# A change to a kernel

A Trainium2 kernel in Tile for eight cores. Each change is traced through the code before it is run; then its result is given, and at the end why.

## The inputs

From the reference program:

~~~python
D_MODEL = 2048
BATCH = 1
SEQ = 512
DEPTH = 2
CHUNK = 64
EPS = 1e-6
NEG = -1e30
CONV_K = 4
HD_A = 128
W_A = D_MODEL // 2
H_A = W_A // HD_A
LOOKBACK = 8
BAND = (LOOKBACK + 1) * CHUNK
REL_MAX = 256
H_B = 4
W_B = D_MODEL // 2
HD_B = W_B // H_B
FORGET_BIAS = 3.0
W_C = D_MODEL // 2
N_BLK_C = 8
BLK_C = W_C // N_BLK_C
C_RG = 8.0
HD_D = 128
W_D = D_MODEL // 2
H_D = W_D // HD_D
EV_SIZES = (W_A, W_A, W_A, W_A, W_B, W_B, W_B, W_B, W_B, 2 * H_B)
OD_SIZES = (W_C, W_C, W_D, W_D, W_D, W_D, H_D, H_D)
EV_IN = sum(EV_SIZES)
OD_IN = sum(OD_SIZES)
W_EV = W_A + W_B
W_OD = W_C + W_D
N_EVEN = (DEPTH + 1) // 2
N_ODD = DEPTH // 2
kernel_name = "hybrid_chunkattn_mlstm_rglru_gdn"
~~~

The reference program's inputs, by name, type and shape, before any split over the cores:

~~~text
x: bfloat16 [1, 512, 2048]
ev_norm: bfloat16 [1, 2048]
ev_w_in: bfloat16 [1, 2048, 9224]
ev_if_bias: bfloat16 [1, 8]
ev_qn_gain: bfloat16 [1, 128]
ev_kn_gain: bfloat16 [1, 128]
ev_rel_bias: bfloat16 [1, 8, 513]
ev_w_out: bfloat16 [1, 2048, 2048]
od_norm: bfloat16 [1, 2048]
od_w_in: bfloat16 [1, 2048, 6160]
od_conv_c_w: bfloat16 [1, 4, 1024]
od_conv_c_b: bfloat16 [1, 1024]
od_gate_w: bfloat16 [1, 8, 128, 256]
od_gate_b: bfloat16 [1, 2048]
od_lambda: bfloat16 [1, 1024]
od_conv_d_w: bfloat16 [1, 4, 3072]
od_a_log: bfloat16 [1, 8]
od_dt_bias: bfloat16 [1, 8]
od_onorm: bfloat16 [1, 128]
od_w_out: bfloat16 [1, 2048, 2048]
~~~

## The kernel

This version passes the check below. Parts that the changes do not touch are left out, as marked.

~~~python
import math
import ml_dtypes
import numpy as np
import concourse.bass as bass
from concourse import mybir
F32 = mybir.dt.float32
BF = mybir.dt.bfloat16
HF = mybir.dt.float16
ACT = mybir.ActivationFunctionType
OP = mybir.AluOpType
AX = mybir.AxisListType
ALL = ("core_a", "core_b", "hbm")
GROUPS = [list(range(8))]
S = 512
D = 2048
EPS = 1e-6
NEG = -1e30
BLOCKS = [(0, 256), (256, 256)]
def input_shard_spec():
    return {
        "ev_rel_bias": (None, ALL, None),
        "ev_w_out": (None, None, ALL),
# ... lines 23 to 31 left out
def _tables():
    i = np.arange(128)
    s, t = i[:, None], i[None, :]
    tabs = [
        (s == t),
        np.ones((128, 128)),
        (s <= t),
        (s + t == 127),
        np.where(s <= t, 0.0, NEG),
        np.where(t < s, 0.0, NEG),
    ]
    strip = np.zeros((128, 512))
    q, c = i[:, None], np.arange(512)[None, :]
    strip[(c >= 448) & (q < 64)] = NEG
    tabs.append(strip)
    for l in range(7):
        b = 1 << l
# ... lines 49 to 54 left out
def kernel(tc, ins, outs):
    nc = tc.nc
    V, A, G, T = nc.vector, nc.scalar, nc.gpsimd, nc.tensor
    out = outs[0]
    x = ins["x"]
    w1 = ins["ev_w_in"]
    w2 = ins["od_w_in"]
    import contextlib
    with contextlib.ExitStack() as es:
        P = es.enter_context(tc.tile_pool(name="pers", bufs=1))
        l1 = contextlib.ExitStack()
        PJ = es.enter_context(tc.tile_pool(name="pj", bufs=2, space=bass.MemoryType.PSUM))
        PSL = [l1.enter_context(tc.tile_pool(name="pa1", bufs=3, space=bass.MemoryType.PSUM)),
               l1.enter_context(tc.tile_pool(name="pb1", bufs=3, space=bass.MemoryType.PSUM))]
        cur = {"P": l1.enter_context(tc.tile_pool(name="l1p", bufs=1)), "W": l1.enter_context(tc.tile_pool(name="l1w", bufs=2))}
        shared = {"w2f": "xt", "wo2": "wqb", "w2z": "wq"}
        layer1 = {"zrow", "qln", "wka", "wkb", "wv", "wza", "wob", "wzb", "xT", "qhT", "khT", "va", "vb", "kbT", "qbT", "sza", "szb", "Mbc",
                  "strip", "dgx0", "dgx1", "dgx2", "dgx3", "xs", "vecs", "gcols", "gcol", "att0", "att1", "mls0", "mls1"}
        single = {"junk", "junk2", "rel_row", "relq", "rqT"}
        def pers(name, shape, dt=BF):
            pool = cur["P"] if name in layer1 else P
            return pool.tile(shape, dt, name=name, tag=shared.get(name, name))
        def wk(tag, shape, dt=BF, bufs=None):
            return cur["W"].tile(shape, dt, name=tag, tag=tag, bufs=1 if tag in single else bufs)
        def pj():
            return PJ.tile([128, 512], F32, name="pjt", tag="pjt")
        def pa(dt=F32):
            return PSL[0].tile([128, 512 if dt == F32 else 1024], dt, name="pat", tag="pat")
        def pb(dt=F32):
            return PSL[1].tile([128, 512 if dt == F32 else 1024], dt, name="pbt", tag="pbt")
        sp = nc.sync.partition_id()
        gp_ = nc.gpsimd.partition_id()
        A.preload_act_table_set("natural_log_exp_and_others")
        def const_col(name, val, n=1):
            t = pers(name, [128, n], F32)
            V.memset(t[:], val)
            return t
        c_eps = const_col("c_eps", EPS)
        c_lnq = const_col("c_lnq", -0.5 * math.log(128.0))
        c_one = const_col("c_one", 1.0)
        zrow = pers("zrow", [128, S], F32)
        V.memset(zrow[:], 0.0)
        tabs_np = _tables()
        tabs_d = nc.inline_tensor(tabs_np, name="tabs")
        ntab = tabs_np.shape[1]
        tabs = pers("tabs", [128, ntab])
        nc.sync.dma_start(out=tabs[:, 0:256], in_=tabs_d[:, 0:256])
        NV = 25
        gcols = pers("gcols", [16, 128])
        vecs = pers("vecs", [NV, 128])
        nc.scalar.dma_start(out=gcols[:], in_=ins["ev_norm"][0].rearrange("(k p) -> k p", p=128))
        rel_d = nc.dram_tensor("rel_scratch", [1, 768], BF)
        nc.gpsimd.dma_start(out=rel_d[:, 0:513], in_=ins["ev_rel_bias"][0])
        nc.gpsimd.dma_start(out=rel_d[:, 513:768].rearrange("a (c o) -> a c o", o=1), in_=ins["ev_rel_bias"][0, 0:1, 512:513].unsqueeze(1).to_broadcast([1, 255, 1]))
        sc_row = pers("sc_row", [1, 32])
        nc.gpsimd.dma_start(out=vecs[2:3, :], in_=ins["ev_qn_gain"][:, :])
        nc.gpsimd.dma_start(out=vecs[3:4, :], in_=ins["ev_kn_gain"][:, :])
        nc.gpsimd.dma_start(out=sc_row[0:1, 0:8], in_=ins["ev_if_bias"][0:1, :])
        nc.gpsimd.dma_start(out=sc_row[0:1, 8:9], in_=ins["od_a_log"][0:1, 0:1])
        nc.gpsimd.dma_start(out=sc_row[0:1, 9:10], in_=ins["od_dt_bias"][0:1, 0:1])
        relq = wk("relq", [128, 512])
        nc.gpsimd.dma_start(out=relq[:], in_=bass.AP(rel_d, 129, [[1, 128], [1, 512]]))
        eye = np.eye(8)
        hot_np = np.concatenate([np.repeat(np.eye(4), 2, axis=0), eye], axis=1)
        hot_d = nc.inline_tensor(hot_np.astype(ml_dtypes.bfloat16), name="onehot")
        nc.gpsimd.dma_start(out=sc_row[0:1, 10:22], in_=hot_d[bass.ds(gp_, 1), :])
        nc.gpsimd.dma_start(out=vecs[0:2, :], in_=ins["od_norm"][0].rearrange("(k p) -> k p", p=128))
        nc.gpsimd.dma_start(out=vecs[4:8, :], in_=ins["od_conv_c_w"][0])
        nc.gpsimd.dma_start(out=vecs[8:9, :], in_=ins["od_conv_c_b"][:, :])
        nc.gpsimd.dma_start(out=vecs[9:10, :], in_=ins["od_gate_b"][0:1, bass.ds(gp_ * 128, 128)])
        nc.gpsimd.dma_start(out=vecs[10:11, :], in_=ins["od_gate_b"][0:1, bass.ds(gp_ * 128 + 1024, 128)])
        nc.gpsimd.dma_start(out=vecs[11:12, :], in_=ins["od_lambda"][:, :])
        for g in range(3):
            nc.gpsimd.dma_start(out=vecs[12 + 4 * g:16 + 4 * g, :], in_=ins["od_conv_d_w"][0, :, bass.ds(gp_ * 128 + 1024 * g, 128)])
        nc.gpsimd.dma_start(out=vecs[24:25, :], in_=ins["od_onorm"][:, :])
        xt = pers("xt", [128, 4, D])
        xv = x[0].rearrange("(n p) d -> p n d", p=128)
        for n in range(4):
            eng = nc.sync if n % 2 == 0 else nc.scalar
            eng.dma_start(out=xt[:, n, :], in_=xv[:, n, :])
        def wload(eng, pid, dst, src, c0, n):
            eng.dma_start(out=dst, in_=src[0, :, bass.ds(c0, n)].rearrange("(k p) c -> p k c", p=128))
        wq = pers("wq", [128, 16, 128])
        wka = pers("wka", [128, 16, 128])
        wv = pers("wv", [128, 16, 264])
        wza = pers("wza", [128, 16, 128])
        wqb = pers("wqb", [128, 16, 256])
        wkb = pers("wkb", [128, 16, 256])
        wob = pers("wob", [128, 16, 128])
        wzb = pers("wzb", [128, 16, 128])
        h2 = sp // 2
        wload(nc.sync, sp, wq[:], w1, sp * 128, 128)
        wload(nc.sync, sp, wka[:], w1, sp * 128 + 1024, 128)
        wload(nc.sync, sp, wv[:, :, 0:128], w1, sp * 128 + 2048, 128)
        wload(nc.sync, sp, wv[:, :, 128:256], w1, sp * 128 + 6144, 128)
        nc.sync.dma_start(out=wv[:, :, 256:264], in_=w1[0, :, 9216:9224].rearrange("(k p) c -> p k c", p=128))
        nc.sync.dma_start(out=tabs[:, 256:1280], in_=tabs_d[:, 256:1280])
        wload(nc.sync, sp, wqb[:], w1, h2 * 256 + 4096, 256)
        wload(nc.sync, sp, wkb[:], w1, h2 * 256 + 5120, 256)
        wload(nc.sync, sp, wza[:], w1, sp * 128 + 3072, 128)
        wload(nc.sync, sp, wob[:], w1, sp * 128 + 7168, 128)
        wload(nc.sync, sp, wzb[:], w1, sp * 128 + 8192, 128)
        xs = pers("xs", [128, 4, 256])
        nc.sync.dma_start(out=xs[:], in_=x[0, :, bass.ds(sp * 256, 256)].rearrange("(n p) c -> p n c", p=128))
        wo1 = pers("wo1", [128, 16, 256])
        nc.sync.dma_start(out=wo1[:], in_=ins["ev_w_out"][0].rearrange("(k p) c -> p k c", p=128))
        w2f = pers("w2f", [128, 16, 5, 128])
        w2z = pers("w2z", [128, 16, 144])
# ... lines 163 to 165 left out
        wload(nc.sync, sp, w2z[:, :, 0:128], w2, sp * 128 + 5120, 128)
        for j, c0 in ((2, 3072), (1, 2048), (3, 4096), (4, 1024)):
            wload(nc.sync, sp, w2f[:, :, j, :], w2, sp * 128 + c0, 128)
        gw = pers("gw", [128, 256])
        nc.sync.dma_start(out=gw[:], in_=ins["od_gate_w"][0, 0])
        wo2 = pers("wo2", [128, 16, 256])
        nc.sync.dma_start(out=wo2[:], in_=ins["od_w_out"][0].rearrange("(k p) c -> p k c", p=128))
        ident = tabs[:, 0:128]
        ones = tabs[:, 128:256]
        J = tabs[:, 384:512]
        m_incl = tabs[:, 512:640]
        m_str = tabs[:, 640:768]
        stripm = tabs[:, 768:1280]
        lvT = [tabs[:, 1280 + 128 * l:1408 + 128 * l] for l in range(7)]
        lv0 = tabs[:, 1280 + 896:1280 + 1024]
        identf = pers("identf", [128, 128], F32)
        onesf = pers("onesf", [128, 128], F32)
        Uf = pers("Uf", [128, 128], F32)
        V.tensor_copy(identf[:], ident)
        V.tensor_copy(onesf[:], ones)
        pv = pa(BF)
        T.transpose(pv[:, 0:16], gcols[:], ident[0:16, 0:16])
        gcol = pers("gcol", [128, 16], F32)
        V.tensor_copy(gcol[:], pv[:, 0:16])
        vc = pers("vc", [128, NV], F32)
        def col(j):
            return vc[:, j - 16:j - 15]
        def rsqrt_cols(name, ss, n, inv):
            r = wk(name, [128, 4], F32)
            A.activation(r[:, 0:n], ss, ACT.Ln, scale=inv, bias=c_eps[:])
            A.activation(r[:, 0:n], r[:, 0:n], ACT.Exp, scale=-0.5)
            return r
        def bcast_cols(dst_psum, cols, n):
            for i in range(n):
                dg = wk("dgf", [128, 128], F32)
                V.tensor_scalar(dg[:], identf[:], cols[:, i:i + 1], None, OP.mult)
                T.matmul(dst_psum[:, i * 128:(i + 1) * 128], lhsT=onesf[:], rhs=dg[:], start=True, stop=True)
        xT = pers("xT", [128, 16, S], HF)
        ssx = pers("ssx", [128, 8], F32)
        ssa = pers("ssa", [128, 4], F32)
        dgx = []
        XA = 1088
        for n in range(4):
            junk = wk("junk", [128, XA])
            A.activation(junk[:], xt[:, n, 0:XA], ACT.Square, accum_out=ssx[:, 2 * n:2 * n + 1])
            junk2 = wk("junk2", [128, D - XA])
            V.tensor_tensor_reduce(junk2[:], xt[:, n, XA:D], xt[:, n, XA:D], 1.0, 0.0, OP.mult, OP.add, ssx[:, 2 * n + 1:2 * n + 2])
            V.tensor_tensor(ssa[:, n:n + 1], ssx[:, 2 * n:2 * n + 1], ssx[:, 2 * n + 1:2 * n + 2], OP.add)
            r = rsqrt_cols("rx", ssa[:, n:n + 1], 1, 1.0 / D)
            dg = pers("dgx%d" % n, [128, 128], HF)
            V.tensor_scalar(dg[:], ident, r[:, 0:1], None, OP.mult)
            dgx.append(dg)
        for k in range(16):
            pt = pa() if k % 2 == 0 else pb()
            for n in range(4):
                T.matmul(pt[:, n * 128:(n + 1) * 128], lhsT=xt[:, n, k * 128:(k + 1) * 128], rhs=dgx[n][:], start=True, stop=True)
            if k % 2 == 0:
                V.tensor_scalar(xT[:, k, :], pt[:], gcol[:, k:k + 1], None, OP.mult)
            else:
                A.activation(xT[:, k, :], pt[:], ACT.Copy, scale=gcol[:, k:k + 1])
        khT = pers("khT", [128, S], HF)
        va = pers("va", [128, 4, 128])
        vb = pers("vb", [128, 4, 129])
# ... lines 229 to 236 left out
        V.memset(hal[:, :, 0:3], 0.0)
        hst = pers("hst", [128, S], F32)
        sbf = [pers("sbf%d" % i, [128, 128]) for i in range(5)]
        def sig_ln(z, n, tag, dt=F32, split=True):
            e = wk(tag, [128, n], F32)
            A.activation(e[:], z, ACT.Exp, scale=-1.0)
            A.activation(e[:], e[:], ACT.Ln, bias=c_one[:])
            return e
        def silu_into(dst, z, n, tag):
            e = sig_ln(z, n, tag)
            A.activation(e[:], e[:], ACT.Exp, scale=-1.0)
            V.tensor_tensor(dst, z, e[:], OP.mult)
        def proj(wt, sel, src, t0, nt):
            p = pj()
            for k in range(16):
                T.matmul(p[:, 0:nt], lhsT=sel(wt, k), rhs=src(k), start=(k == 0), stop=(k == 15))
            return p
        qhT = pers("qhT", [128, S], HF)
        qbT = pers("qbT", [128, 2, S])
        gc = pers("gc", [128, 2, 4], F32)
        ysend = [pers("ysend%d" % b, [128, 2, BLOCKS[b][1]]) for b in range(len(BLOCKS))]
        att = [pers("att%d" % b, [128, BLOCKS[b][1]], F32) for b in range(len(BLOCKS))]
        mls = [pers("mls%d" % b, [128, BLOCKS[b][1]], F32) for b in range(len(BLOCKS))]
        full = lambda k: xT[:, k, :]
        pv = pb(BF)
        T.transpose(pv[:, 0:NV], vecs[:], ident[0:NV, 0:NV])
        V.tensor_copy(vc[:], pv[:, 0:NV])
        psc = pb()
        T.matmul(psc[:, 0:22], lhsT=ones[0:1, :], rhs=sc_row[0:1, 0:22], start=True, stop=True)
        scb = pers("scb", [128, 22], F32)
        V.tensor_copy(scb[:], psc[:, 0:22])
        nexpal = pers("nexpal", [128, 1], F32)
        A.activation(nexpal[:], scb[:, 8:9], ACT.Exp)
        V.tensor_scalar(nexpal[:], nexpal[:], -1.0, None, OP.mult)
        gqs = pers("gqs", [128, 1], F32)
        V.tensor_scalar(gqs[:], col(18), 128.0 ** -0.5, None, OP.mult)
        def qk_norm(wt, dst, gain):
            p = proj(wt, lambda w, k: w[:, k, :], full, 0, S)
            sq = wk("qsq", [128, S])
            A.activation(sq[:], p[:], ACT.Square)
            p2 = pb()
            T.matmul(p2[:], lhsT=ones, rhs=sq[:], start=True, stop=True)
            lg = wk("qln", [128, S], F32)
            A.activation(lg[:], p2[:], ACT.Ln, scale=1.0 / 128, bias=c_eps[:])
            A.activation(lg[:], lg[:], ACT.Exp, scale=-0.5)
            V.scalar_tensor_tensor(dst, p[:], gain, lg[:], OP.mult, OP.mult)
        qk_norm(wq, qhT[:], gqs[:])
        qk_norm(wka, khT[:], col(19))
        for ti in range(4):
            p = pj()
            for k in range(16):
                T.matmul(p[:, 0:264], lhsT=xT[:, k, ti * 128:(ti + 1) * 128], rhs=wv[:, k, :], start=(k == 0), stop=(k == 15))
            A.copy(va[:, ti, :], p[:, 0:128])
            V.tensor_copy(vb[:, ti, 0:128], p[:, 128:256])
            hs = wk("hs", [128, 2, 4], F32)
            V.tensor_tensor(hs[:], p[:, 256:264].rearrange("p (a h) -> p a h", a=2), scb[:, 0:8].rearrange("p (a h) -> p a h", a=2), OP.add)
            V.tensor_tensor(hs[:], hs[:], scb[:, 10:14].unsqueeze(1).to_broadcast([128, 2, 4]), OP.mult)
            V.tensor_reduce(gc[:, :, ti], hs[:], AX.X, OP.add)
        V.tensor_copy(Uf[:], tabs[:, 256:384])
        li, lp = gc[:, 0, :], gc[:, 1, :]
        ab = wk("gab", [128, 3, 4], F32)
        V.scalar_tensor_tensor(ab[:, 0, :], lp, -1.0, lp, OP.mult, OP.max)
        A.activation(ab[:, 1, :], ab[:, 0, :], ACT.Exp, scale=-1.0)
        A.activation(ab[:, 2, :], ab[:, 1, :], ACT.Ln, bias=c_one[:])
        V.scalar_tensor_tensor(lfc[:], lp, 0.0, ab[:, 2, :], OP.min, OP.subtract)
        pF = pb()
        for ti in range(4):
            T.matmul(pF[:, ti:ti + 1], lhsT=Uf[:], rhs=lfc[:, ti:ti + 1], start=True, stop=(ti == 0))
            for j in range(ti):
                T.matmul(pF[:, ti:ti + 1], lhsT=onesf[:], rhs=lfc[:, j:j + 1], start=False, stop=(j == ti - 1))
        V.tensor_copy(fcol[:], pF[:, 0:4])
        V.tensor_tensor(acol[:], li, fcol[:], OP.subtract)
        pac = pb()
        bcast_cols(pac, acol, 4)
        V.tensor_tensor_scan(Mbc[:], pac[:], zrow[:], 0.0, OP.max, OP.add)
        Md = wk("Md", [128, S], F32, bufs=1)
        for i in range(4):
            G.tensor_tensor(Md[:, i * 128:(i + 1) * 128], Mbc[:, i * 128:(i + 1) * 128], m_incl, OP.subtract)
        pM = pb()
        mcol = pers("mcol", [128, 4], F32)
        for i in range(4):
            T.matmul(pM[:, i:i + 1], lhsT=Mbc[0:1, i * 128:(i + 1) * 128], rhs=onesf[0:1, 0:1], start=True, stop=True)
        V.tensor_tensor(mcol[:], pM[:, 0:4], fcol[:], OP.add)
        A.activation(mcol[:], mcol[:], ACT.Exp, scale=-1.0)
        strip = pers("strip", [128, 512])
        ptq = pb(BF)
        for j in range(4):
            T.transpose(ptq[:, j * 128:(j + 1) * 128], relq[:, j * 128:(j + 1) * 128], ident)
        rqT = wk("rqT", [128, 512])
        V.tensor_copy(rqT[:], ptq[:, 0:512])
        pst = pb()
        for j in range(4):
            jj = 3 - j
            T.matmul(pst[:, j * 128:(j + 1) * 128], lhsT=rqT[:, jj * 128:(jj + 1) * 128], rhs=J, start=True, stop=True)
        V.tensor_tensor(strip[:], pst[:], stripm, OP.add)
        lam = col(27)
        sl = pers("sl", [128, 4], F32)
        V.scalar_tensor_tensor(sl[:, 0:1], lam, -1.0, lam, OP.mult, OP.max)
        A.activation(sl[:, 1:2], sl[:, 0:1], ACT.Exp, scale=-1.0)
        A.activation(sl[:, 2:3], sl[:, 1:2], ACT.Ln, bias=c_one[:])
        V.tensor_scalar(sl[:, 3:4], lam, -1.0, 0.0, OP.mult, OP.max)
        u4 = pers("u4", [128, 1], F32)
        n4 = pers("n4", [128, 1], F32)
        V.tensor_tensor(u4[:], sl[:, 2:3], sl[:, 3:4], OP.add)
        V.tensor_scalar(u4[:], u4[:], 8.0, None, OP.mult)
        V.tensor_scalar(n4[:], u4[:], -1.0, None, OP.mult)
        n8 = pers("n8", [128, 1], F32)
        V.tensor_scalar(n8[:], u4[:], -2.0, None, OP.mult)
        dgw = pers("dgw", [128, 16, 128])
        for g in range(4):
            for j in range(4):
                src = 20 + j if g == 0 else 28 + 4 * (g - 1) + j
                V.tensor_scalar(dgw[:, g * 4 + j, :], ident, col(src), None, OP.mult)
        def attention(ti):
            b, i = ti // 2, ti % 2
            nk = (ti + 1) * 128
            psx = pa()
            T.matmul(psx[:, 0:nk], lhsT=qhT[:, ti * 128:(ti + 1) * 128], rhs=khT[:, 0:nk], start=True, stop=False)
            T.matmul(psx[:, 0:nk], lhsT=ident, rhs=strip[:, 512 - nk:512], start=False, stop=True)
            mx = wk("mx", [128, 3], F32)
            V.tensor_reduce(mx[:, 0:1], psx[:, 0:nk], AX.X, OP.max, negate=True)
            pe = wk("pe", [128, 512], HF)
            A.activation(pe[:, 0:nk], psx[:, 0:nk], ACT.Exp, bias=mx[:, 0:1], accum_out=mx[:, 1:2])
            V.reciprocal(mx[:, 2:3], mx[:, 1:2])
            dg = wk("dgs", [128, 128], HF)
            V.tensor_scalar(dg[:], ident, mx[:, 2:3], None, OP.mult)
            pt = pa()
            for j in range(ti + 1):
                T.matmul(pt[:, j * 128:(j + 1) * 128], lhsT=pe[:, j * 128:(j + 1) * 128], rhs=dg[:], start=True, stop=True)
            pT = wk("pT", [128, 512], HF)
            A.copy(pT[:, 0:nk], pt[:, 0:nk])
            po = pa()
            for j in range(ti + 1):
                T.matmul(po[:, 0:128], lhsT=va[:, j, :], rhs=pT[:, j * 128:(j + 1) * 128], start=(j == 0), stop=(j == ti))
            V.tensor_copy(att[b][:, i * 128:(i + 1) * 128], po[:, 0:128])
        def mlstm(b):
            t0, nt = BLOCKS[b]
            nq = nt // 128
            i0 = t0 // 128
            PTs = []
            for j in range(i0 + nq):
                tb = max(0, j * 128 - t0)
                n = nt - tb
                pS = pb()
                for c in range(2):
                    T.matmul(pS[:, 0:n], lhsT=kbT[:, c, j * 128:(j + 1) * 128], rhs=qbT[:, c, t0 + tb:t0 + nt], start=(c == 0), stop=(c == 1))
                Wt = wk("Wt", [128, nt], F32)
                if j >= i0:
                    A.activation(Wt[:, 0:128], Md[:, t0 + tb:t0 + tb + 128], ACT.Exp, scale=-1.0, bias=acol[:, j:j + 1])
                    if n > 128:
                        A.activation(Wt[:, 128:n], Mbc[:, t0 + tb + 128:t0 + nt], ACT.Exp, scale=-1.0, bias=acol[:, j:j + 1])
                else:
                    A.activation(Wt[:, 0:n], Mbc[:, t0 + tb:t0 + nt], ACT.Exp, scale=-1.0, bias=acol[:, j:j + 1])
                PT = wk("PT", [128, nt], bufs=4)
                V.scalar_tensor_tensor(PT[:, 0:n], pS[:, 0:n], 1.0 / 16, Wt[:, 0:n], OP.mult, OP.mult)
                PTs.append((tb, PT))
            phT = pb()
            for i in range(nq):
                ti = i0 + i
                pn = pb()
                for j in range(ti + 1):
                    tb, PT = PTs[j]
                    T.matmul(pn[:, 0:129], lhsT=PT[:, i * 128 - tb:(i + 1) * 128 - tb], rhs=vb[:, j, :], start=(j == 0), stop=(j == ti))
                dn = wk("dn", [128, 2], F32)
                A.activation(dn[:, 0:1], pn[:, 128:129], ACT.Abs)
                V.tensor_tensor(dn[:, 0:1], dn[:, 0:1], mcol[:, ti:ti + 1], OP.max)
                V.reciprocal(dn[:, 1:2], dn[:, 0:1])
                dg = wk("dgm", [128, 128])
                V.tensor_scalar(dg[:], ident, dn[:, 1:2], None, OP.mult)
                nm = wk("nm", [128, 128])
                A.copy(nm[:], pn[:, 0:128])
                T.matmul(phT[:, i * 128:(i + 1) * 128], lhsT=nm[:], rhs=dg[:], start=True, stop=True)
            V.tensor_copy(mls[b][:], phT[:, 0:nt])
        def gates1(b):
            t0, nt = BLOCKS[b]
            src = lambda k: xT[:, k, t0:t0 + nt]
            def zpre(wt, tag):
                p = proj(wt, lambda w, k: w[:, k, :], src, t0, nt)
                z = wk(tag, [128, nt], F32)
                V.tensor_scalar(z[:], p[:, 0:nt], -44.0, None, OP.max)
                return z
            za = zpre(wza, "z0")
            ea = sig_ln(za[:], nt, "z1")
            A.activation(ea[:], ea[:], ACT.Exp, scale=-1.0)
            V.tensor_tensor(za[:], za[:], att[b][:], OP.mult)
            V.tensor_tensor(ysend[b][:, 0, :], za[:], ea[:], OP.mult)
            ob = zpre(wob, "z2")
            eo = sig_ln(ob[:], nt, "z3")
            zb = zpre(wzb, "z4")
            ez = sig_ln(zb[:], nt, "z5")
            V.tensor_tensor(zb[:], zb[:], mls[b][:], OP.mult)
            V.tensor_tensor(eo[:], eo[:], ez[:], OP.add)
            A.activation(eo[:], eo[:], ACT.Exp, scale=-1.0)
            V.tensor_tensor(ysend[b][:, 1, :], zb[:], eo[:], OP.mult)
        for ti in range(4):
            attention(ti)
        for c in range(2):
            p = proj(wqb, lambda w, k: w[:, k, c * 128:(c + 1) * 128], full, 0, S)
            A.copy(qbT[:, c, :], p[:])
        for c in range(2):
            p = proj(wkb, lambda w, k: w[:, k, c * 128:(c + 1) * 128], full, 0, S)
            V.tensor_copy(kbT[:, c, :], p[:])
        mlstm(0)
        mlstm(1)
        def gather(name, src, free, pool, tag, bufs=1):
            dst = pool.tile([128, 8] + free, src.dtype, name=name, tag=tag, bufs=bufs)
            letters = "abc"[:len(free)]
            pat = "R p " + " ".join(letters) + " -> S p R " + " ".join(letters)
            with tc.collective(replica_groups=GROUPS, shared_outs=[dst[:]], sems=1) as cc:
                (recv,) = cc.sems
                inc = cc.remote_dma_broadcast_einops(dst[:], src, remote_sem=recv, repeat=pat)
                cc.wait_inc(recv, inc, acquire=[dst[:]])
            return dst
        def mid(b, yall):
            t0, nt = BLOCKS[b]
            nq = nt // 128
            i0 = t0 // 128
            xsend = pers("xsend%d" % b, [128, 2, nt])
            sqs = []
            for mt in range(2):
                p = pj()
                for i in range(nq):
                    T.matmul(p[:, i * 128:(i + 1) * 128], lhsT=xs[:, i0 + i, mt * 128:(mt + 1) * 128], rhs=ident, start=(i == 0), stop=False)
                for w in range(2):
                    for r in range(8):
                        T.matmul(p[:, 0:nt], lhsT=wo1[:, w * 8 + r, mt * 128:(mt + 1) * 128], rhs=yall[:, r, w, :], start=False, stop=(w == 1 and r == 7))
                V.tensor_scalar(xsend[:, mt, :], p[:, 0:nt], col(16 + mt), None, OP.mult)
                sq = wk("x1sq", [128, nt])
                A.activation(sq[:], p[:, 0:nt], ACT.Square)
                A.copy(x1T[:, mt, t0:t0 + nt], p[:, 0:nt])
                sqs.append(sq)
            pss = pb()
            for i in range(nq):
                for mt in range(2):
                    T.matmul(pss[:, i:i + 1], lhsT=sqs[mt][:, i * 128:(i + 1) * 128], rhs=ones[:, 0:1], start=(mt == 0), stop=(mt == 1))
            sss = pers("sss%d" % b, [128, nq], F32)
            V.tensor_copy(sss[:], pss[:, 0:nq])
# ... lines 474 to 482 left out
        cur["W"] = es.enter_context(tc.tile_pool(name="l2w", bufs=1))
        cur["P"] = cur["W"]
        Q = [es.enter_context(tc.tile_pool(name="qa", bufs=3, space=bass.MemoryType.PSUM)),
             es.enter_context(tc.tile_pool(name="qb", bufs=3, space=bass.MemoryType.PSUM))]
        y2g = [pers("y2g%d" % t, [128, 128]) for t in range(4)]
        y2r = [pers("y2r%d" % b, [128, BLOCKS[b][1]]) for b in range(2)]
        class Odd:
            def __init__(self, b, xall, sall):
                self.b, self.xall, self.sall = b, xall, sall
                self.t0, self.nt = BLOCKS[b]
                self.nq = self.nt // 128
                self.i0 = self.t0 // 128
            def wk(self, tag, shape, dt=BF, bufs=None):
                return wk("%s_%d" % (tag, self.b), shape, dt, bufs)
            def ps(self, dt=F32):
                return Q[self.b].tile([128, 256 if dt == F32 else 512], dt, name="q", tag="q")
            def pj(self):
                return pj()
            def silu(self, pc, name):
                nt = self.nt
                z = self.wk("cz", [128, nt], F32, 2)
                V.tensor_scalar(z[:], pc, -44.0, None, OP.max)
                e = self.wk("cze", [128, nt], F32, 2)
                A.activation(e[:], z[:], ACT.Exp, scale=-1.0)
                A.activation(e[:], e[:], ACT.Ln, bias=c_one[:])
                A.activation(e[:], e[:], ACT.Exp, scale=-1.0)
                r = self.wk(name, [128, nt])
                V.tensor_tensor(r[:], z[:], e[:], OP.mult)
                return r
            def project(self, g):
                xall = self.xall
                return proj(w2f, lambda w, k: w[:, k, g, :], lambda k: xall[:, k // 2, k % 2, :], self.t0, self.nt)
            def conv(self, g, pc):
                t0, nt = self.t0, self.nt
                p = self.project(g)
                V.tensor_tensor(hal[:, g, 3 + t0:3 + t0 + nt], p[:, 0:nt], self.R2[:], OP.mult)
                for j in range(4):
                    T.matmul(pc[:, 0:nt], lhsT=dgw[:, g * 4 + j, :], rhs=hal[:, g, t0 + j:t0 + j + nt], start=(j == 0), stop=(j == 3))
                return pc[:, 0:nt]
            def head(self):
                nq, nt, wk, xall = self.nq, self.nt, self.wk, self.xall
                ss2 = wk("ss2", [128, 4], F32)
                V.tensor_reduce(ss2[:, 0:nq], self.sall[:].rearrange("p r q -> p q r"), AX.X, OP.add)
                r2 = rsqrt_cols("r2_%d" % self.b, ss2[:, 0:nq], nq, 1.0 / D)
                prb = self.ps()
# ... lines 528 to 533 left out
                for i in range(nq):
# ... lines 535 to 537 left out
                    hs = wk("hs", [128, 2, 8], F32)
                    V.tensor_tensor(hs[:], p[:, 128:144].rearrange("p (a h) -> p a h", a=2), scb[:, 14:22].unsqueeze(1).to_broadcast([128, 2, 8]), OP.mult)
                    V.tensor_reduce(ac[:, 0:2, i], hs[:], AX.X, OP.add)
                    zr = wk("zr%d" % i, [128, 128], F32)
                    V.tensor_scalar(zr[:], p[:, 0:128], r2[:, i:i + 1], -44.0, OP.mult, OP.max)
                    silu_into(zs[:, i, :], zr[:], 128, "zre%d_%d" % (i, self.b))
                V.tensor_tensor(ac[:, 0:2, 0:nq], ac[:, 0:2, 0:nq], r2[:, 0:nq].unsqueeze(1).to_broadcast([128, 2, nq]), OP.mult)
                V.tensor_scalar(ac[:, 0, :], ac[:, 0, :], scb[:, 9:10], None, OP.add)
                apre = ac[:, 0, :]
                V.scalar_tensor_tensor(ac[:, 2, :], apre, -1.0, apre, OP.mult, OP.max)
                V.tensor_scalar(ac[:, 3, :], ac[:, 1, :], -44.0, None, OP.max)
                A.activation(ac[:, 2:4, :], ac[:, 2:4, :], ACT.Exp, scale=-1.0)
                A.activation(ac[:, 2:4, :], ac[:, 2:4, :], ACT.Ln, bias=c_one[:])
                self.beta = beta = wk("beta", [128, 4, nq], F32)
                A.activation(beta[:, 0, :], ac[:, 3, :], ACT.Exp, scale=-1.0)
                V.scalar_tensor_tensor(ac[:, 5, :], apre, 0.0, ac[:, 2, :], OP.max, OP.add)
                V.tensor_scalar(ac[:, 6, :], ac[:, 5, :], nexpal[:], None, OP.mult)
                pd = self.ps()
                T.matmul(pd[:, 0:nq], lhsT=Uf[:], rhs=ac[:, 6, :], start=True, stop=True)
                T.matmul(pd[:, nq:2 * nq], lhsT=onesf[:], rhs=ac[:, 6, :], start=True, stop=True)
                self.dc = dc = wk("dc", [128, 6, nq], F32)
                V.tensor_copy(dc[:, 0:2, :], pd[:, 0:2 * nq].rearrange("p (a q) -> p a q", a=2))
                dec, dl = dc[:, 0, :], dc[:, 1, :]
                V.tensor_scalar(dc[:, 2, :], dec, -1.0, None, OP.mult)
                V.tensor_tensor(dc[:, 3, :], dl, dec, OP.subtract)
                A.activation(dc[:, 3, :], dc[:, 3, :], ACT.Exp)
                A.activation(dc[:, 4, :], dl, ACT.Exp)
                A.activation(dc[:, 5, :], dec, ACT.Exp)
                V.tensor_tensor(beta[:, 2, :], beta[:, 0, :], dc[:, 5, :], OP.mult)
                pdb = self.ps()
# ... lines 568 to 572 left out
                for i in range(nq):
                    cs = slice(i * 128, (i + 1) * 128)
                    V.scalar_tensor_tensor(m2[:, cs], pdb[:, cs], -1.0, m_str, OP.mult, OP.add)
                    A.activation(gm[:, cs], m2[:, cs], ACT.Exp, bias=dc[:, 0, i:i + 1])
                self.E = wk("E", [128, nt])
                A.activation(self.E[:], pdb[:, 0:nt], ACT.Exp)
                for i in range(nq):
                    cs = slice(i * 128, (i + 1) * 128)
                    V.tensor_tensor(m1[:, cs], pdb[:, cs], m_incl, OP.add)
                    A.activation(gT[:, cs], m1[:, cs], ACT.Exp, bias=dc[:, 2, i:i + 1])
                self.kT = self.l2(k2, 0.0, "kT")
                pG = self.ps()
                for i in range(nq):
                    cs = slice(i * 128, (i + 1) * 128)
                    T.matmul(pG[:, cs], lhsT=self.kT[:, cs], rhs=self.kT[:, cs], start=True, stop=True)
                self.Am = wk("Am", [128, nt])
                for i in range(nq):
                    cs = slice(i * 128, (i + 1) * 128)
                    V.scalar_tensor_tensor(self.Am[:, cs], pG[:, cs], beta[:, 0, i:i + 1], gm[:, cs], OP.mult, OP.mult)
                pA = self.ps(BF)
                for i in range(nq):
                    cs = slice(i * 128, (i + 1) * 128)
                    T.transpose(pA[:, cs], self.Am[:, cs], ident)
                self.AT = wk("AT", [128, nt])
                V.tensor_copy(self.AT[:], pA[:, 0:nt])
            def l2(self, src, bias, name):
                nt = self.nt
                sq = self.wk(name + "sq", [128, nt])
                V.tensor_tensor(sq[:], src[:], src[:], OP.mult)
                p2 = self.ps()
                T.matmul(p2[:, 0:nt], lhsT=ones, rhs=sq[:], start=True, stop=True)
                lg = self.wk(name + "ln", [128, nt], F32)
                A.activation(lg[:], p2[:, 0:nt], ACT.Ln, bias=c_eps[:])
                A.activation(lg[:], lg[:], ACT.Exp, scale=-0.5, bias=bias)
                d = self.wk(name, [128, nt])
                V.tensor_tensor(d[:], src[:], lg[:], OP.mult)
                return d
            def inverse(self):
                nq, nt, wk = self.nq, self.nt, self.wk
                Am, AT = self.Am, self.AT
                def rep_(m):
                    return m.unsqueeze(1).to_broadcast([128, nq, 128])
                def v3(t):
                    return t[:].rearrange("p (q c) -> p q c", q=nq)
                Tm = wk("Tm", [128, nt], bufs=2)
                TT = wk("TT", [128, nt], bufs=2)
                t_ = wk("tm0", [128, nt])
                V.tensor_tensor(v3(t_), v3(Am), rep_(lv0), OP.mult)
                V.tensor_tensor(v3(Tm), rep_(ident), v3(t_), OP.subtract)
                t_ = wk("tm1", [128, nt])
                V.tensor_tensor(v3(t_), v3(AT), rep_(lvT[0]), OP.mult)
                V.tensor_tensor(v3(TT), rep_(ident), v3(t_), OP.subtract)
                for l in range(1, 7):
                    B = wk("Bl", [128, nt], bufs=3)
                    V.tensor_tensor(v3(B), v3(AT), rep_(lvT[l]), OP.mult)
                    pY = self.ps()
                    for i in range(nq):
                        cs = slice(i * 128, (i + 1) * 128)
                        T.matmul(pY[:, cs], lhsT=B[:, cs], rhs=Tm[:, cs], start=True, stop=True)
                    Y = wk("Y", [128, nt], bufs=2)
                    A.copy(Y[:], pY[:, 0:nt])
                    p2 = self.ps()
                    if l < 6:
                        p1 = self.ps()
                        for i in range(nq):
                            cs = slice(i * 128, (i + 1) * 128)
                            T.matmul(p1[:, cs], lhsT=TT[:, cs], rhs=Y[:, cs], start=True, stop=True)
                    for i in range(nq):
                        cs = slice(i * 128, (i + 1) * 128)
                        T.matmul(p2[:, cs], lhsT=Y[:, cs], rhs=TT[:, cs], start=True, stop=True)
                    if l < 6:
                        Tn = wk("Tm", [128, nt], bufs=2)
# ... lines 645 to 648 left out
                    TT = Tn
                self.TT = TT
            def rest(self):
# ... lines 652 to 657 left out
                G.tensor_tensor(self.qd[:], qT[:], self.E[:], OP.mult)
                pk = self.ps(BF)
                for i in range(nq):
                    T.transpose(pk[:, i * 128:(i + 1) * 128], kT[:, i * 128:(i + 1) * 128], ident)
                self.kb = kb = wk("kb", [128, nt])
                self.kd = kd = wk("kd", [128, nt])
                for i in range(nq):
                    cs = slice(i * 128, (i + 1) * 128)
                    A.activation(kb[:, cs], pk[:, cs], ACT.Copy, scale=beta[:, 2, i:i + 1])
                    A.activation(kd[:, cs], pk[:, cs], ACT.Copy, scale=dc[:, 3, i:i + 1])
                pv_ = self.ps(BF)
                for i in range(nq):
                    T.transpose(pv_[:, i * 128:(i + 1) * 128], v2[:, i * 128:(i + 1) * 128], ident)
                self.vbt = vbt = wk("vbt", [128, nt])
                for i in range(nq):
                    cs = slice(i * 128, (i + 1) * 128)
                    A.activation(vbt[:, cs], pv_[:, cs], ACT.Copy, scale=beta[:, 0, i:i + 1])
                pH = self.ps()
                for i in range(nq):
                    cs = slice(i * 128, (i + 1) * 128)
                    T.matmul(pH[:, cs], lhsT=kT[:, cs], rhs=qT[:, cs], start=True, stop=True)
                self.QK = wk("QK", [128, nt])
                V.tensor_tensor(self.QK[:], pH[:, 0:nt], self.gT[:], OP.mult)
# ... lines 681 to 738 left out
                def gate(j, tag):
                    e = wk(tag, [128, nt], F32)
                    V.tensor_scalar(e[:], pp[:, j * nt:(j + 1) * nt], col(25 + j), -44.0, OP.add, OP.max)
                    A.activation(e[:], e[:], ACT.Exp, scale=-1.0)
                    A.activation(e[:], e[:], ACT.Ln, bias=c_one[:])
                    A.activation(e[:], e[:], ACT.Exp, scale=-1.0)
                    return e
# ... lines 746 to 802 left out
        for ti in range(4):
            final(ti, yr[ti // 2], yg[ti])
~~~

## The check

Each version is built for the chip and then run in the instruction-level simulator with its race detector on. The run must end, and the outputs must be finite and agree with the reference within bounds. A version can fail by a data race, a semaphore race, a deadlock, NaN or inf, wrong values, a read of memory that it has not written, or a refusal by the build. The simulator fills memory that was never written with NaN and refuses most reads of bytes that still belong to an earlier tile. Tile gives a tile its slot at its first write; tiles of one tag take their slots in the order in which the code first writes them, while other ready work may be reordered; a deadlock over slots is found when the kernel is built. The race detector takes semaphore waits and drains, with what follows from them, as order. Queue order serves between TensorE's matmuls and transposes, except in the row-tile case below; on another engine it does not order a compute instruction's write after an earlier compute instruction's read, whatever the distance. It also counts as data races, when nothing orders them, two engines on one PSUM bank and 32-partition quadrant, reads included; two matmuls from different row tiles of one tiling mode into one bank and quadrant; and two Pool instructions in which different Q7 cores both read or both write the same 16 partitions, the cores being counted from each operand's start partition. A wait on an engine's compute instruction covers its earlier compute instructions. Most reads of SBUF or PSUM bytes last written under another tensor's name are refused, padding included.

## Change 1, to the kernel above

~~~diff
--- before.py
+++ after.py
@@ -102,13 +102,15 @@
         NV = 25
         gcols = pers("gcols", [16, 128])
         vecs = pers("vecs", [NV, 128])
+        V.memset(vecs[:], 0.0)
         nc.scalar.dma_start(out=gcols[:], in_=ins["ev_norm"][0].rearrange("(k p) -> k p", p=128))
         rel_d = nc.dram_tensor("rel_scratch", [1, 768], BF)
         nc.gpsimd.dma_start(out=rel_d[:, 0:513], in_=ins["ev_rel_bias"][0])
         nc.gpsimd.dma_start(out=rel_d[:, 513:768].rearrange("a (c o) -> a c o", o=1), in_=ins["ev_rel_bias"][0, 0:1, 512:513].unsqueeze(1).to_broadcast([1, 255, 1]))
         sc_row = pers("sc_row", [1, 32])
-        nc.gpsimd.dma_start(out=vecs[2:3, :], in_=ins["ev_qn_gain"][:, :])
-        nc.gpsimd.dma_start(out=vecs[3:4, :], in_=ins["ev_kn_gain"][:, :])
+        qkg = pers("qkg", [128, 2])
+        nc.gpsimd.dma_start(out=qkg[:, 0:1], in_=ins["ev_qn_gain"].rearrange("a p -> p a"))
+        nc.gpsimd.dma_start(out=qkg[:, 1:2], in_=ins["ev_kn_gain"].rearrange("a p -> p a"))
         nc.gpsimd.dma_start(out=sc_row[0:1, 0:8], in_=ins["ev_if_bias"][0:1, :])
         nc.gpsimd.dma_start(out=sc_row[0:1, 8:9], in_=ins["od_a_log"][0:1, 0:1])
         nc.gpsimd.dma_start(out=sc_row[0:1, 9:10], in_=ins["od_dt_bias"][0:1, 0:1])
@@ -133,7 +135,8 @@
             eng = nc.sync if n % 2 == 0 else nc.scalar
             eng.dma_start(out=xt[:, n, :], in_=xv[:, n, :])
         def wload(eng, pid, dst, src, c0, n):
-            eng.dma_start(out=dst, in_=src[0, :, bass.ds(c0, n)].rearrange("(k p) c -> p k c", p=128))
+            for h in range(4):
+                eng.dma_start(out=dst[:, 4 * h:4 * h + 4, :], in_=src[0, 512 * h:512 * h + 512, bass.ds(c0, n)].rearrange("(k p) c -> p k c", p=128))
         wq = pers("wq", [128, 16, 128])
         wka = pers("wka", [128, 16, 128])
         wv = pers("wv", [128, 16, 264])
@@ -258,18 +261,9 @@
         att = [pers("att%d" % b, [128, BLOCKS[b][1]], F32) for b in range(len(BLOCKS))]
         mls = [pers("mls%d" % b, [128, BLOCKS[b][1]], F32) for b in range(len(BLOCKS))]
         full = lambda k: xT[:, k, :]
-        pv = pb(BF)
-        T.transpose(pv[:, 0:NV], vecs[:], ident[0:NV, 0:NV])
-        V.tensor_copy(vc[:], pv[:, 0:NV])
-        psc = pb()
-        T.matmul(psc[:, 0:22], lhsT=ones[0:1, :], rhs=sc_row[0:1, 0:22], start=True, stop=True)
-        scb = pers("scb", [128, 22], F32)
-        V.tensor_copy(scb[:], psc[:, 0:22])
-        nexpal = pers("nexpal", [128, 1], F32)
-        A.activation(nexpal[:], scb[:, 8:9], ACT.Exp)
-        V.tensor_scalar(nexpal[:], nexpal[:], -1.0, None, OP.mult)
-        gqs = pers("gqs", [128, 1], F32)
-        V.tensor_scalar(gqs[:], col(18), 128.0 ** -0.5, None, OP.mult)
+        gqk = pers("gqk", [128, 2], F32)
+        V.tensor_scalar(gqk[:, 0:1], qkg[:, 0:1], 128.0 ** -0.5, None, OP.mult)
+        V.tensor_copy(gqk[:, 1:2], qkg[:, 1:2])
         def qk_norm(wt, dst, gain):
             p = proj(wt, lambda w, k: w[:, k, :], full, 0, S)
             sq = wk("qsq", [128, S])
@@ -280,8 +274,15 @@
             A.activation(lg[:], p2[:], ACT.Ln, scale=1.0 / 128, bias=c_eps[:])
             A.activation(lg[:], lg[:], ACT.Exp, scale=-0.5)
             V.scalar_tensor_tensor(dst, p[:], gain, lg[:], OP.mult, OP.mult)
-        qk_norm(wq, qhT[:], gqs[:])
-        qk_norm(wka, khT[:], col(19))
+        qk_norm(wq, qhT[:], gqk[:, 0:1])
+        qk_norm(wka, khT[:], gqk[:, 1:2])
+        psc = pb()
+        T.matmul(psc[:, 0:22], lhsT=ones[0:1, :], rhs=sc_row[0:1, 0:22], start=True, stop=True)
+        scb = pers("scb", [128, 22], F32)
+        V.tensor_copy(scb[:], psc[:, 0:22])
+        nexpal = pers("nexpal", [128, 1], F32)
+        A.activation(nexpal[:], scb[:, 8:9], ACT.Exp)
+        V.tensor_scalar(nexpal[:], nexpal[:], -1.0, None, OP.mult)
         for ti in range(4):
             p = pj()
             for k in range(16):
@@ -318,35 +319,6 @@
             T.matmul(pM[:, i:i + 1], lhsT=Mbc[0:1, i * 128:(i + 1) * 128], rhs=onesf[0:1, 0:1], start=True, stop=True)
         V.tensor_tensor(mcol[:], pM[:, 0:4], fcol[:], OP.add)
         A.activation(mcol[:], mcol[:], ACT.Exp, scale=-1.0)
-        strip = pers("strip", [128, 512])
-        ptq = pb(BF)
-        for j in range(4):
-            T.transpose(ptq[:, j * 128:(j + 1) * 128], relq[:, j * 128:(j + 1) * 128], ident)
-        rqT = wk("rqT", [128, 512])
-        V.tensor_copy(rqT[:], ptq[:, 0:512])
-        pst = pb()
-        for j in range(4):
-            jj = 3 - j
-            T.matmul(pst[:, j * 128:(j + 1) * 128], lhsT=rqT[:, jj * 128:(jj + 1) * 128], rhs=J, start=True, stop=True)
-        V.tensor_tensor(strip[:], pst[:], stripm, OP.add)
-        lam = col(27)
-        sl = pers("sl", [128, 4], F32)
-        V.scalar_tensor_tensor(sl[:, 0:1], lam, -1.0, lam, OP.mult, OP.max)
-        A.activation(sl[:, 1:2], sl[:, 0:1], ACT.Exp, scale=-1.0)
-        A.activation(sl[:, 2:3], sl[:, 1:2], ACT.Ln, bias=c_one[:])
-        V.tensor_scalar(sl[:, 3:4], lam, -1.0, 0.0, OP.mult, OP.max)
-        u4 = pers("u4", [128, 1], F32)
-        n4 = pers("n4", [128, 1], F32)
-        V.tensor_tensor(u4[:], sl[:, 2:3], sl[:, 3:4], OP.add)
-        V.tensor_scalar(u4[:], u4[:], 8.0, None, OP.mult)
-        V.tensor_scalar(n4[:], u4[:], -1.0, None, OP.mult)
-        n8 = pers("n8", [128, 1], F32)
-        V.tensor_scalar(n8[:], u4[:], -2.0, None, OP.mult)
-        dgw = pers("dgw", [128, 16, 128])
-        for g in range(4):
-            for j in range(4):
-                src = 20 + j if g == 0 else 28 + 4 * (g - 1) + j
-                V.tensor_scalar(dgw[:, g * 4 + j, :], ident, col(src), None, OP.mult)
         def attention(ti):
             b, i = ti // 2, ti % 2
             nk = (ti + 1) * 128
@@ -428,16 +400,48 @@
             V.tensor_tensor(eo[:], eo[:], ez[:], OP.add)
             A.activation(eo[:], eo[:], ACT.Exp, scale=-1.0)
             V.tensor_tensor(ysend[b][:, 1, :], zb[:], eo[:], OP.mult)
-        for ti in range(4):
-            attention(ti)
         for c in range(2):
             p = proj(wqb, lambda w, k: w[:, k, c * 128:(c + 1) * 128], full, 0, S)
             A.copy(qbT[:, c, :], p[:])
+        strip = pers("strip", [128, 512])
+        ptq = pb(BF)
+        for j in range(4):
+            T.transpose(ptq[:, j * 128:(j + 1) * 128], relq[:, j * 128:(j + 1) * 128], ident)
+        rqT = wk("rqT", [128, 512])
+        V.tensor_copy(rqT[:], ptq[:, 0:512])
+        pst = pb()
+        for j in range(4):
+            jj = 3 - j
+            T.matmul(pst[:, j * 128:(j + 1) * 128], lhsT=rqT[:, jj * 128:(jj + 1) * 128], rhs=J, start=True, stop=True)
+        V.tensor_tensor(strip[:], pst[:], stripm, OP.add)
+        for ti in range(4):
+            attention(ti)
         for c in range(2):
             p = proj(wkb, lambda w, k: w[:, k, c * 128:(c + 1) * 128], full, 0, S)
             V.tensor_copy(kbT[:, c, :], p[:])
         mlstm(0)
         mlstm(1)
+        pv = pb(BF)
+        T.transpose(pv[:, 0:NV], vecs[:], ident[0:NV, 0:NV])
+        V.tensor_copy(vc[:], pv[:, 0:NV])
+        lam = col(27)
+        sl = pers("sl", [128, 4], F32)
+        V.scalar_tensor_tensor(sl[:, 0:1], lam, -1.0, lam, OP.mult, OP.max)
+        A.activation(sl[:, 1:2], sl[:, 0:1], ACT.Exp, scale=-1.0)
+        A.activation(sl[:, 2:3], sl[:, 1:2], ACT.Ln, bias=c_one[:])
+        V.tensor_scalar(sl[:, 3:4], lam, -1.0, 0.0, OP.mult, OP.max)
+        u4 = pers("u4", [128, 1], F32)
+        n4 = pers("n4", [128, 1], F32)
+        V.tensor_tensor(u4[:], sl[:, 2:3], sl[:, 3:4], OP.add)
+        V.tensor_scalar(u4[:], u4[:], 8.0, None, OP.mult)
+        V.tensor_scalar(n4[:], u4[:], -1.0, None, OP.mult)
+        n8 = pers("n8", [128, 1], F32)
+        V.tensor_scalar(n8[:], u4[:], -2.0, None, OP.mult)
+        dgw = pers("dgw", [128, 16, 128])
+        for g in range(4):
+            for j in range(4):
+                src = 20 + j if g == 0 else 28 + 4 * (g - 1) + j
+                V.tensor_scalar(dgw[:, g * 4 + j, :], ident, col(src), None, OP.mult)
         def gather(name, src, free, pool, tag, bufs=1):
             dst = pool.tile([128, 8] + free, src.dtype, name=name, tag=tag, bufs=bufs)
             letters = "abc"[:len(free)]
~~~

### Trace

1. The diff, hunk by hunk.
 - Hunk 1: adds `V.memset(vecs[:], 0.0)` over 25 x 128 bf16. Drops the two DMAs into `vecs` rows 2 and 3. Adds `qkg` [128, 2] bf16, filled by two gpsimd DMAs from `rearrange("a p -> p a")`.
 - Hunk 2: `wload` becomes four DMAs, each of 4 k-planes and 512 source rows.
 - Hunk 3: removes the `vecs` transpose, `psc`, `scb`, `nexpal` and `gqs` from this place; adds `gqk` [128, 2] F32.
 - Hunk 4: `qk_norm` takes columns of `gqk`; `psc` (tag `pbt`), `scb` and `nexpal` now follow both calls.
 - Hunk 5: removes `strip`, `ptq`, `rqT`, `pst`, `lam`, `sl`, `u4`, `n4`, `n8` and `dgw` from this place.
 - Hunk 6: the `qbT` projections come before the strip block, then attention, `kbT`, `mlstm`; after those the `vecs` transpose, `vc`, `sl` and the rest, and `dgw`.

2. `vecs` bytes. After the memset, DMAs write rows 0-1, 4-7, 8, 9, 10, 11, then `12 + 4 * g:16 + 4 * g` for g = 0, 1, 2 (12-15, 16-19, 20-23), and 24. Rows 2 and 3 receive no DMA. Does the transpose of `vecs[:]` then read unwritten bytes? `V.memset(vecs[:], 0.0)` writes all 25 rows under the same name, so rows 2 and 3 are zero and `vc` columns 2 and 3 are zero. A NaN there would have spread, since the transpose is a matmul over all 25 partitions; zeros do not.

3. Memset against DMA. VectorE writes and gpsimd-queue DMAs overwrite the same rows. Both are accesses to one tile, and Tile records write-after-write and makes the DMA wait for the memset. The memset reads nothing and waits for nothing, so the gpsimd queue is held only briefly. It starts at partition 0 and writes SBUF, which VectorE may do.

4. Who still reads columns 2 and 3 of `vc`? `col(18)` and `col(19)` were read by `gqs` and the second `qk_norm`; both reads are gone. The printed remaining reads are `col(16 + mt)` (0, 1), `col(20 + j)` (4-7), `col(25 + j)` (9, 10), `col(27)` (11), and `28 + 4 * (g - 1) + j` (12-23). None meets 2 or 3. The left-out rglru and final lines may use others; the rows that remain for them (8 and 24) are still filled.

5. `qkg` shapes. `ev_qn_gain` was copied as `[:, :]` into `vecs[2:3, :]`, so it is [1, 128]. `"a p -> p a"` gives [128, 1] with partition step 1 and a last dim of count 1; the destination `qkg[:, 0:1]` is [128, 1]. Shapes agree. Could the 2-byte pieces be refused? The Trainium skill's DMA page says a non-contiguous last dim lowers to one descriptor per element; here that is 128 elements per DMA, far below any descriptor limit. The destination's partition is dim 0. Whether the builder objects to the size-1 last dim carrying step 128 cannot be read from the code; a one-element dim has no second element to step to. This stays as a small open risk of a refusal.

6. `qkg` values. Destination is bf16, as `vecs` was, and gpsimd DMA may cast. Column 0 and column 1 together cover all bytes read. `gqk[:, 0:1]` is the gain times 128^-0.5 in F32, the product that `gqs` held; `gqk[:, 1:2]` is the plain gain, as `col(19)` was. `V.scalar_tensor_tensor(dst, p[:], gain, lg[:], ...)` has one PSUM tensor and an SBUF scalar: only one PSUM tensor input, so legal. All start at partition 0, so no quadrant difference.

7. `wload` loop. For h = 0: planes 0:4, rows 0:512, row = 128k + p for k 0..3. For h = 1: planes 4:8, rows 512:1024. For h = 3: planes 12:16, rows 1536:2048. Plane 4h + k' holds row 512h + 128k' + p = 128(4h + k') + p, the mapping of the single DMA. For `wv[:, :, 128:256]` the slice is [128, 4, 128]; for `wqb[:]` [128, 4, 256]; for `w2f[:, :, j, :]` still three dims after the index, so `dst[:, 4h:4h+4, :]` is [128, 4, 128]. Source after rearrange is [128, 4, n]. All match, last dim contiguous, partition in dim 0.

8. Completion with four DMAs. Could a matmul on k = 15 start when only the first quarter landed? Tile derives a dependency from each DMA write to each overlapping read, so k = 15 waits on the h = 3 write. The DMAs write disjoint bytes, so their lack of order is harmless.

9. Reused slots and the sync queue. `w2z` takes the slot of `wq`, `w2f` that of `xt`, `wo2` that of `wqb`. `wo2` is the last load on the sync queue and waits for the `qbT` projections; these need `wqb` and `xT`, whose loads lie ahead on the queue. `w2z` waits for the first `qk_norm`, which needs `wq`, `xT` and `gqk`, the latter from the gpsimd queue. `w2f` waits for the `xt` readers. None of these readers needs something queued behind the waiting DMA. No cycle. Lines 163 to 165 are left out, so their order cannot be checked, but they did not change; a `wload` there takes the same mapping if its `dst` has three dims.

10. PSUM tags. `pbt` has 3 slots. First-write order in the moved part: two `p2`, `psc`, `pF`, `pac`, `pM`, `ptq`, `pst`, the `mlstm` tiles, then `pv`. Each of `psc`, `ptq`, `pst`, `pv` is evacuated by one VectorE instruction that needs no later `pbt` tile: `rqT` is copied from `ptq` before `pst` is filled. In `mlstm`, `pn` and `phT` hold two slots and the next `pn` the third. No slot cycle. `pv` still comes before `mid`, which uses `pb()` too, so pool `pb1` is open. pa holds attention only.

11. Definition before use after the moves. `scb` is first read in the `ti` loop by `scb[:, 0:8]`, after its copy from `psc`. `strip` is first read in `attention`, called after its write; it needs `J` and `stripm` from `tabs[:, 256:1280]`, loaded ahead of `wqb`, and `relq`. `vc` is first read at `lam = col(27)`, after its copy. `attention`, `mlstm` and `gates1` read no `col`. `nexpal`, `sl`, `n8` and `dgw` are first used by layer 2 code. Python closures such as `col` bind `vc`, which exists early.

12. Space. `qkg` and `gqk` add 12 bytes per partition before padding and `gqs` goes; the growth is tiny and the total cannot be formed.

13. Forecast. No fault follows from the printed lines. The riskiest new access is the transpose of `vecs[:]` with rows 2 and 3 no longer loaded, closed by `V.memset(vecs[:], 0.0)`; the next is the element-wise `qkg` load, closed by matching [128, 1] shapes, with a small residual chance of a refusal by the build. A pass is expected.

Verdict before the run: it passes the check (chance of passing: 84 in 100).

### Result

The version passed the check.

## Why change 1 passed

A near version produced NaN or inf:

~~~text
concourse.bass_interp.WorkerFailure: Worker process crashed during simulation: 1 (exit code 1), 2 (exit code 1), 3 (exit code 1), 4 (exit code 1), 5 (exit code 1), 6 (exit code 1), 7 (exit code 1), 8 (exit code 1)
Worker 1 raised bass_rust.NonfiniteError: pbt_877 has 256 nan elements, 8%
(The other workers' errors are in this exception's `raised`, and on stderr.)
~~~

From that version to this one:

~~~diff
--- before.py
+++ after.py
@@ -103,4 +103,5 @@
         gcols = pers("gcols", [16, 128])
         vecs = pers("vecs", [NV, 128])
+        V.memset(vecs[:], 0.0)
         nc.scalar.dma_start(out=gcols[:], in_=ins["ev_norm"][0].rearrange("(k p) -> k p", p=128))
         rel_d = nc.dram_tensor("rel_scratch", [1, 768], BF)
~~~

The weakest place is `vecs`. Its rows 2 and 3 held the two gains. Those now load into `qkg`, and no printed DMA writes the two rows, yet `T.transpose(pv[:, 0:NV], vecs[:], ident[0:NV, 0:NV])` still reads all 25. `V.memset(vecs[:], 0.0)` writes every row under that name before the DMAs overwrite the others, so the two rows are zero.

The near version differs only by that memset, and its message fits. 128 partitions by `NV = 25` columns make 3200 elements. Two columns make 256, which is 8% of 3200: "pbt_877 has 256 nan elements, 8%". The tile carries the tag `pbt`, as `pv` does. The message does not name the instruction, but the moved transpose is the only printed instruction that reads `vecs`, and it writes a `pbt` tile.

The deciding rule comes from the checker: never-written memory is NaN, and here the NaN that the transpose puts into `pv`, which `V.tensor_copy(vc[:], pv[:, 0:NV])` reads, is a failure. It needs no later consumer of `vc` columns 2 or 3: no printed `col(...)` call picks them, and the values that layer 1 needs come from `gqk`. In the kernel before the change, DMAs of `ev_qn_gain` and `ev_kn_gain` filled the rows. On a chip the near version is not run.

The trace in hindsight. The forecast was right, and step 2 decided it. False in step 2: "A NaN there would have spread"; the message shows 256 NaN, two columns of 25. Step 9: "whose loads lie ahead on the queue"; `xt` planes 1 and 3, which `xT` needs, load through `nc.scalar`. Step 10: "pa holds attention only"; `pv = pa(BF)` and the even-k `xT` tiles use it too. Step 11: "`scb` is first read in the `ti` loop"; `nexpal` reads `scb[:, 8:9]` before it. In the same step `nexpal` and `sl` are "first used by layer 2 code", but their own blocks read them. None of these alters the verdict. The pass settles step 5's doubt about the build refusing the `qkg` load. Steps 4, 9 and 11 rested partly on left-out lines.

To carry over. When loads are redirected out of a packed tile, list which of its rows still get a write and whether a whole-tile read such as a transpose remains; if one remains and its result is read whole, as `pv` is here, the unused rows need an initial write under that tile's name, or the reads must leave them out, even if no `col(...)` call uses their columns.
